# A change to a kernel

A Trainium2 kernel in Tile. Each change is traced through the code before it is run; then its result is given, and at the end why.

## The inputs

From the reference program:

~~~python
D_MODEL = 1024
BATCH = 1
SEQ = 1024
DEPTH = 1
DEC_BATCH = 8
DEC_SEQ = 8
PAST_LEN = 2048
PAGE_SIZE = 128
HEAD_DIM = 64
ATT_WIDTH = D_MODEL // 2
ATT_HEADS = ATT_WIDTH // HEAD_DIM
ATT_KV_HEADS = ATT_HEADS // 4
ATT_GROUP = ATT_HEADS // ATT_KV_HEADS
KV_WIDTH = ATT_KV_HEADS * HEAD_DIM
WINDOW = 128
MLSTM_WIDTH = D_MODEL - ATT_WIDTH
MLSTM_DV = 128
MLSTM_HEADS = MLSTM_WIDTH // MLSTM_DV
MLSTM_DK = MLSTM_DV // 2
MQK_WIDTH = MLSTM_HEADS * MLSTM_DK
MLSTM_CHUNK = 64
MIX_WIDTH = ATT_WIDTH + MLSTM_WIDTH
IN_WIDTH = ATT_WIDTH + 2 * KV_WIDTH + 2 * MQK_WIDTH + 2 * MLSTM_WIDTH + 2 * MLSTM_HEADS
MEM_TOKENS = 256
CROSS_HEADS = 4
CROSS_HEAD_DIM = 64
CROSS_WIDTH = CROSS_HEADS * CROSS_HEAD_DIM
FFN_HIDDEN = -(-(8 * D_MODEL) // (3 * 256)) * 256
FORGET_BIAS = 3.0
EPS = 1e-6
kernel_name = "hymba_swa_sink_mlstm_decoder_step"
~~~

The reference program's inputs, by name, type and shape:

~~~text
x_prompt: float32 [1, 1024, 1024]
x_sample: float32 [8, 8, 1024]
mem_prompt: float32 [1, 256, 1024]
cache_swa_k: float32 [1, 8, 128, 2, 64]
cache_swa_v: float32 [1, 8, 128, 2, 64]
state_mlstm_C: float32 [1, 8, 4, 128, 64]
state_mlstm_n: float32 [1, 8, 4, 64]
state_mlstm_m: float32 [1, 8, 4]
cache_mem_k: float32 [1, 8, 256, 4, 64]
cache_mem_v: float32 [1, 8, 256, 4, 64]
w_in: float32 [1, 1024, 2312]
b_igate: float32 [1, 4]
b_fgate: float32 [1, 4]
attn_sinks: float32 [1, 8]
g_mlstm_head: float32 [1, 512]
w_out: float32 [1, 1024, 1024]
g_mix: float32 [1, 1024]
g_cross: float32 [1, 1024]
g_mem: float32 [1, 1024]
w_cq: float32 [1, 1024, 256]
w_ck: float32 [1, 1024, 256]
w_cv: float32 [1, 1024, 256]
w_co: float32 [1, 256, 1024]
g_ffn: float32 [1, 1024]
w_gate: float32 [1, 1024, 2816]
w_up: float32 [1, 1024, 2816]
w_down: float32 [1, 2816, 1024]
g_final: float32 [1024]
~~~

## The kernel

This version passes the check below. Parts that the changes do not touch are left out, as marked.

~~~python
from contextlib import ExitStack, nullcontext
import numpy as np
import concourse.bass as bass
import concourse.tile as tile
from concourse import mybir
from concourse._compat import with_exitstack
F32 = mybir.dt.float32
F32R = mybir.dt.float32r
AF = mybir.ActivationFunctionType
ALU = mybir.AluOpType
AX = mybir.AxisListType
P = 128
D = 1024
NK = D // P
TP = 1024
TS = 64
T = TP + TS
NB = TP // P
# ... lines 19 to 24 stand in the diff
EPS = 1e-6
NEG = -1.0e30
V_MIX, V_CROSS, V_FFN, V_FIN, V_MEM = 0, 8, 16, 24, 32
V_HEAD, V_BG, V_SINK, V_SROW, V_M0T, V_M0R = 40, 44, 52, 60, 61, 65
V_N = 73
C_ID, C_CAUS, C_CAUSS, C_BM, C_M0, C_M1 = 0, 128, 256, 320, 328, 584
C_N = 840
C_TRI, C_LAST, C_TRIS, C_LASTS = 0, 128, 256, 320
C_GN = 384
@with_exitstack
def tile_hymba_step(
    ctx: ExitStack,
    tc: tile.TileContext,
    xT, memT, win_f, win_a, win_b, wout, wcq, wck, wcv, wco, wgu, wdn,
    vec, cst, cst_g, cst_sw, cst_sel, swa_kT, swa_v, st_C, cm_k, cm_v,
    o_y, o_kp, o_vp, o_Cp, o_mp, o_mk, o_mv, o_ks, o_vs, o_Cs, o_ms,
):
    nc = tc.nc
    V, A, G, TE = nc.vector, nc.scalar, nc.gpsimd, nc.tensor
    kp = ctx.enter_context(tc.tile_pool(name="kp", bufs=1))
    dr = ctx.enter_context(tc.tile_pool(name="dr", bufs=1, space=bass.MemoryType.DRAM))
    mix = ExitStack()
    sl = mix.enter_context(tc.tile_pool(name="sl", bufs=1))
    wp = mix.enter_context(tc.tile_pool(name="wp", bufs=2))
    tp = mix.enter_context(tc.tile_pool(name="tp", bufs=10))
    cp = mix.enter_context(tc.tile_pool(name="cp", bufs=1))
# ... lines 51 to 53 left out
    def slot(tag, shape, dt=F32, name="slot"):
        return (kp if tag in "mzr" else sl).tile([P] + shape, dt, tag=tag, name=name, bufs=BUFS[tag])
# ... lines 56 to 79 left out
    def split(hi, lo, src, scale=None, eng=None):
        if scale is None:
            A.activation(hi, src, AF.Copy)
            (eng or V).tensor_tensor(lo, src, hi.bitcast(F32), ALU.subtract)
        else:
            if eng is V:
                V.tensor_scalar_mul(hi, src, scale)
            else:
                A.activation(hi, src, AF.Copy, scale=scale)
            V.scalar_tensor_tensor(lo, src, scale, hi.bitcast(F32), ALU.mult, ALU.subtract)
    def load_w(src, nk, nf=P, tag=None, eng=None):
        raw = wp.tile([P, nk, nf], F32, tag="wraw", name="wraw", bufs=2)
        for i, a in enumerate(src if isinstance(src, list) else [src]):
            nc.sync.dma_start(raw[:, i * a.shape[1]:(i + 1) * a.shape[1], :], a)
# ... lines 94 to 96 left out
        else:
            hi, lo = slot(tag, [nk, nf], F32R, name="whis"), slot(tag, [nk, nf], F32R, name="wlos")
        split(hi, lo, raw, eng=eng)
        return hi, lo
    def load_ahead(srcs):
        todo, ahead = iter(srcs), []
        def step():
            for src, eng in todo:
                ahead.append(load_w(src, 8, eng=eng))
                break
# ... lines 107 to 113 left out
        mm(out, ahi, blo, False, False, skip)
        return mm(out, alo, bhi, False, stop, skip)
    def gemm_chunk(w, xs, c0, c1, k0=0):
        hi, lo = w
        acc = mmps()
        n = len(xs)
        for k in range(n):
            mm3(acc[:, :c1 - c0], hi[:, k0 + k, :], lo[:, k0 + k, :],
                xs[k][0][:, c0:c1], xs[k][1][:, c0:c1], k == 0, k == n - 1)
        return acc[:, :c1 - c0]
# ... lines 124 to 129 stand in the diff
        xr.append(slot("cm"[k % 2], [T], name="xraw"))
        nc.sync.dma_start(xr[k], xT[k])
        xt = "x" if k < 6 else "z"
        hi, lo = slot(xt, [T], F32R, name="xhi"), slot(xt, [T], F32R, name="xlo")
        split(hi, lo, xr[k], gcol(V_MIX, k), V if k % 2 else A)
        xs.append((hi, lo))
        if k == 0:
            w = load_w(win_f[0], NK)
        if k == 0:
            w1 = load_w(win_f[1], NK)
    nc.sync.dma_start(c, cst)
    sums = []
    for k in range(NK):
        sq = slot("q", [T], name="sq")
        A.activation(sq, xr[k], AF.Square)
        if k % 4 == 0:
            sums.append(sq)
        else:
            (G if k < 4 else V).tensor_tensor(sums[-1], sums[-1], sq, ALU.add)
    rstd = slot("r", [T], name="rstd")
    acc3, acc4 = [scps(), scps(), ops([512])], [mmps() for _ in range(3)]
    for k in range(NK):
        for w_, ac in ((w, acc3), (w1, acc4)):
            for (c0, c1), a in zip(CH, ac):
                last = mm3(a[:, :c1 - c0], w_[0][:, k, :], w_[1][:, k, :],
                           xs[k][0][:, c0:c1], xs[k][1][:, c0:c1], k == 0, k == NK - 1)
    for c0, c1 in CH:
        s_ps = ptps([512])
        with tc.issue_after(last.ins):
            for i in range(2):
                mm(s_ps[:, :c1 - c0], ones, sums[i][:, c0:c1], i == 0, i == 1)
        rstd_from(rstd[:, c0:c1], s_ps[:, :c1 - c0], D)
    kf = slot("q", [T], name="kf")
    kn = cp.tile([P, TS], F32, name="kn")
    khi, klo = slot("c", [T], F32R, name="khi"), slot("c", [T], F32R, name="klo")
    for (c0, c1), a in zip(CH, acc3):
        V.tensor_tensor(kf[:, c0:c1], a[:, :c1 - c0], rstd[:, c0:c1], ALU.mult)
        split(khi[:, c0:c1], klo[:, c0:c1], kf[:, c0:c1])
    M4 = [None] * 4
    M4[2] = slot("m", [T], name="mqk")
    for (c0, c1), a in zip(CH, acc4):
        V.scalar_tensor_tensor(M4[2][:, c0:c1], a[:, :c1 - c0], 0.125, rstd[:, c0:c1], ALU.mult, ALU.mult)
    nc.sync.dma_start(o_kp, kf[:, TP - P:TP])
    V.tensor_copy(kn, kf[:, TP:T])
    rt = small(NB + 1, "rt", 1)
    V.memset(rt, 0.0)
    r_ps = ops([16])
    for b in range(NB + 1):
        m = min(P, T - b * P)
        TE.transpose(r_ps[:m, b:b + 1], rstd[0:1, b * P:b * P + m], ident[0:1, 0:1])
    V.tensor_copy(rt[:, :NB], r_ps[:, :NB])
    V.tensor_copy(rt[:TS, NB:NB + 1], r_ps[:TS, NB:NB + 1])
    vp = slot("c", [NB, P], name="vp")
    vs = cp.tile([TS, P], F32, name="vs")
    gt = small((NB + 1) * 8, "gt", 1)
    G.memset(gt, 0.0)
    gt3 = gt.rearrange("p (b e) -> p b e", e=8)
    mvx = [slot("c", [2, 4, 129], name="mvx") for _ in range(4)]
    mvx.append(cp.tile([P, 1, 4, 129], F32, name="mvs"))
    for i in range(5):
        G.memset(mvx[i][:, :, :, P:P + 1], 1.0)
    def tok_w(src, n, per, tags):
        parts = []
        for k0 in range(0, NK, per):
            tag = tags[k0 // per]
            raw = wp.tile([P, per, n], F32, tag="wraw", name="wrawt", bufs=2)
            nc.sync.dma_start(raw, src[:, k0:k0 + per, :])
            hi, lo = slot(tag[0], [per, n], F32R, name="wthi"), slot(tag[-1], [per, n], F32R, name="wtlo")
            split(hi, lo, raw)
            parts.append((hi, lo))
        return lambda k: (parts[k // per][0][:, k % per, :], parts[k // per][1][:, k % per, :])
    def tok_gemm(w, b, n, src=None):
        src = src or xs
        m = min(P, T - b * P)
        acc = mmps()
        for k in range(NK):
            wh, wl = w(k)
            mm3(acc[:m, :n], src[k][0][:, b * P:b * P + m], src[k][1][:, b * P:b * P + m],
# ... lines 208 to 210 left out
    for b in range(NB + 1):
        acc, m = tok_gemm(wa, b, 264)
        r = rt[:m, b:b + 1]
        if b < NB:
            A.activation(vp[:, b, :], acc[:, 0:P], AF.Copy, scale=r)
        else:
            A.activation(vs, acc[:m, 0:P], AF.Copy, scale=r)
        V.scalar_tensor_tensor(gt3[:m, b, :], acc[:m, P:P + 8], r, vv[:m, V_BG:V_BG + 8],
                               ALU.mult, ALU.add)
        A.activation(mvx[b // 2][:m, b % 2, 0, 0:P], acc[:m, 136:264], AF.Copy, scale=r)
    nc.sync.dma_start(o_vp, vp[:, NB - 1, :])
    wb = tok_w(win_b, 384, 2, ("q", "m", "q", "mc"))
    for b in range(NB + 1):
        acc, m = tok_gemm(wb, b, 384)
# ... lines 225 to 230 stand in the diff
        for i in range(2):
            raw = slot("r", [4, 256], name="memraw")
            nc.sync.dma_start(raw, memT[:, 4 * i:4 * i + 4, :])
            hi, lo = slot("q", [4, 256], F32R, name="memhi"), slot("q", [4, 256], F32R, name="memlo")
            for k in range(4):
                split(hi[:, k, :], lo[:, k, :], raw[:, k, :], gcol(V_MEM, 4 * i + k))
                ms.append((hi[:, k, :], lo[:, k, :]))
            sq = slot("c", [4, 256], name="memsq")
            A.activation(sq, raw, AF.Square)
            for k in range(4):
                if i + k == 0:
                    V.tensor_copy(mss, sq[:, 0, :])
                else:
                    V.tensor_tensor(mss, mss, sq[:, k, :], ALU.add)
        for f in range(2):
# ... lines 246 to 259 left out
            V.tensor_tensor(kvf[:, f, :], acc[:, 0:256], mr, ALU.mult)
            nc.sync.dma_start(o_mk[f], kvf[:, f, :])
        w2 = [load_w(wcv[:, 4 * i:4 * i + 4, :], 4, 256) for i in range(2)]
        for b in range(2):
# ... lines 264 to 268 left out
            A.activation(kvf[:, 2 + b, :], acc[:, 0:256], AF.Copy, scale=mrt[:, b:b + 1])
            nc.sync.dma_start(o_mv[b], kvf[:, 2 + b, :])
    NH = (NB + 1) * 4
# ... lines 272 to 282 left out
    V.scalar_tensor_tensor(ab3, fg, -1.0, fg, ALU.mult, ALU.max)
    e, _ = gtmp(1)
    A.activation(e, ab, AF.Exp, scale=-1.0)
    u, _ = gtmp(2)
    V.tensor_scalar_add(u, e, 1.0)
    d1, _ = gtmp(3)
    V.tensor_scalar_add(d1, u, -1.0)
    V.tensor_tensor(d1, e, d1, ALU.subtract)
    ru, _ = gtmp(4)
    V.reciprocal(ru, u)
    V.tensor_tensor(d1, d1, ru, ALU.mult)
    lnu, _ = gtmp(5)
    A.activation(lnu, u, AF.Ln)
    V.tensor_tensor(d1, d1, lnu, ALU.add)
    lf, lf3 = gtmp(6)
    V.tensor_scalar(lf3, fg, 0.0, None, ALU.min)
    V.tensor_tensor(lf, lf, d1, ALU.subtract)
    NP_ = NB * 4
# ... lines 301 to 303 left out
    bb, _ = gsm("g_b")
# ... lines 305 to 308 left out
    V.tensor_tensor(gg3, gt3[:, :, 0:4], bb.rearrange("p (b h) -> p b h", h=4), ALU.subtract)
# ... lines 310 to 317 left out
    V.reduce_max(gmx, grow, axis=AX.X)
# ... lines 319 to 325 left out
    for h in range(4):
        V.tensor_tensor_scan(mend[:, h::4], glast[:, h::4], blast[:, h::4], 0.0, ALU.max, ALU.add)
# ... lines 328 to 335 left out
    m0b, _ = gsm("g_m0")
# ... lines 337 to 345 left out
    Md = dr.tile([NB, 4 * P], F32, name="Md")
    nc.sync.dma_start(Md.rearrange("b (h t) -> (b h) t", h=4), Mr)
    Mds = dr.tile([1, 4 * TS], F32, name="Mds")
    nc.sync.dma_start(Mds.rearrange("o (h t) -> (o h) t", h=4), Ms)
    Wr, Ws = gr[:NP_, 2], gr[:4, 3, 0:TS]
    A.activation(Wr, Mr, AF.Exp, scale=-1.0, bias=m0r)
    V.tensor_tensor(Ws.rearrange("p (b t) -> p b t", t=8),
                    vv[:4, V_M0R:V_M0R + 8].unsqueeze(2).to_broadcast([4, 8, 8]),
                    Ms.rearrange("p (b t) -> p b t", t=8), ALU.subtract)
    A.activation(Ws, Ws, AF.Exp)
    Wd = dr.tile([NB, 4 * P], F32, name="Wd")
    nc.sync.dma_start(Wd.rearrange("b (h t) -> (b h) t", h=4), Wr)
    Wds = dr.tile([1, 4 * TS], F32, name="Wds")
# ... lines 359 to 362 left out
    Mt, _ = gsm("g_M")
# ... lines 364 to 369 left out
    ML, _ = gsm("g_ML")
# ... lines 371 to 373 left out
    wi, _ = gsm("g_wi")
    V.tensor_tensor(wi, m0b, Mt, ALU.subtract)
    A.activation(wi, wi, AF.Exp)
    wk, _ = gsm("g_wk")
    V.tensor_tensor(wk, gg, ML, ALU.subtract)
    A.activation(wk, wk, AF.Exp)
    wc, _ = gsm("g_wc")
    V.tensor_tensor(wc, m0b, ML, ALU.subtract)
# ... lines 382 to 384 left out
    mt, _ = gsm("g_mt")
    V.tensor_tensor(mt, bb, Mt, ALU.add)
    for b in range(8):
        nc.sync.dma_start(o_ms[b:b + 1, :], mt[b * 8 + 7:b * 8 + 8, NP_:NH])
    emt, _ = gsm("g_em")
    A.activation(emt, mt, AF.Exp, scale=-1.0)
    for i, (wi_, pre) in ((1, (2, 0.125)), (2, (3, None)), (3, (4, None))):
        w = load_w(win_f[wi_], NK)
        t = slot("m", [T], name="mqk")
        M4[(i + 2) % 4] = t
        for c0, c1 in CH:
            acc = gemm_chunk(w, xs, c0, c1)
            if pre is not None:
                V.scalar_tensor_tensor(t[:, c0:c1], acc, pre, rstd[:, c0:c1], ALU.mult, ALU.mult)
            else:
                V.tensor_tensor(t[:, c0:c1], acc, rstd[:, c0:c1], ALU.mult)
# ... lines 401 to 408 left out
    def mlstm_w(src, m):
        wb = tmp([2, m], name="wb")
        for h2 in range(2):
            nc.sync.dma_start(wb[h2 * 64:h2 * 64 + 64],
                              src.rearrange("o (j z t) -> o z j t", z=2, t=m)[:, h2].to_broadcast([64, 2, m]))
        return wb
    def mlstm_head_out(nb, blk, m, c0, junk):
# ... lines 416 to 418 left out
        V.scalar_tensor_tensor(rec[:m], rec[:m], -1.0, rec[:m], ALU.mult, ALU.max)
        V.tensor_tensor(rec[:m], rec[:m], emt[:m, blk * 4:blk * 4 + 4], ALU.max)
        V.reciprocal(rec[:m], rec[:m])
        hh = tmp([4, P], name="hh")
        for z in range(2):
            V.tensor_tensor(hh[:m, z::2], nb[z][:m, :, 0:P],
                            rec[:m, z::2].unsqueeze(2).to_broadcast([m, 2, P]), ALU.mult)
# ... lines 426 to 428 left out
        done = rstd_from(q2[:m], q2[:m], P)
        V.tensor_tensor(hh[:m], hh[:m], q2[:m].unsqueeze(2).to_broadcast([m, 4, P]), ALU.mult)
# ... lines 431 to 433 left out
        for h in range(4):
            A.activation(M4[h][:, c0:c0 + m], ht[:, h, :m], AF.Copy, scale=hg[:, h:h + 1])
        return done
    def mlstm_S(blk, m, c0, bc, caus):
        dd = bc
        G.tensor_tensor(dd[:m], caus.unsqueeze(1).to_broadcast([m, 4, m]), bc[:m], ALU.subtract)
        for h in range(4):
            A.activation(dd[:m, h, :], dd[:m, h, :], AF.Exp, bias=gg[:m, blk * 4 + h:blk * 4 + h + 1])
# ... lines 442 to 445 left out
        S = tmp([4, m], name="S")
        for h2 in range(2):
            V.tensor_tensor(S[:m, h2::2], kq[h2][:m, 0:2 * m].rearrange("p (j t) -> p j t", j=2),
                            dd[:m, h2::2], ALU.mult)
        return S
    def mlstm_kw(blk, m, c0):
# ... lines 452 to 455 left out
        V.tensor_tensor(kw[:m], kt[:m].rearrange("p j (h d) -> p (j h) d", h=2),
                        wk[:m, blk * 4:blk * 4 + 4].unsqueeze(2).to_broadcast([m, 4, 64]), ALU.mult)
        return kw
    def mlstm_sample():
# ... lines 460 to 462 left out
        for i in range(2):
            t = slot("c", [2, 4, 129], name="CS")
            nc.sync.dma_start(t, st_C[:, 2 * i:2 * i + 2])
            CS += [t[:, 0], t[:, 1]]
        S = mlstm_S(NB, TS, TP, bc, c[:TS, C_CAUSS:C_CAUSS + TS])
        wb = mlstm_w(Wds, TS)
        QZ = slot("c", [T], name="QZ")
        G.memset(QZ, 0.0)
        for h in range(4):
            pr = slice((h % 2) * 64, (h % 2) * 64 + 64)
            src = M4[h // 2][pr, TP:T].rearrange("p (a b t) -> p a b t", a=4, b=2)
            for b2 in range(2):
                dst = QZ[b2 * 64:b2 * 64 + 64, h * 256:h * 256 + 320].rearrange("p (a x) -> p a x", x=80)
                V.tensor_tensor(dst[:, :, b2 * 8:b2 * 8 + 8], src[:, :, b2, :],
                                wb[pr, h // 2].rearrange("p (a b t) -> p a b t", a=4, b=2)[:, :, b2, :], ALU.mult)
        kw = mlstm_kw(NB, TS, TP)
        mv = mvx[4][:TS, 0]
        nb, num = mlstm_ps()
        for h in range(4):
            mm(num[h][:TS], S[:TS, h, :], mv[:, h, :], True, False)
            for p in range(4):
                mm(num[h][:TS], QZ[:, h * 256 + p * 64:h * 256 + p * 64 + 64], CS[p][:, h, :], False, p == 3)
        done = mlstm_head_out(nb, NB, TS, TP, S.rearrange("p h t -> p (h t)")[:, 0:P])
# ... lines 486 to 492 left out
        for h in range(4):
            kz = tmp([8, 64], name="kz")
            V.tensor_tensor(kz[:TS], kw[:TS, h:h + 1, :].to_broadcast([TS, 8, 64]),
                            c[:TS, C_BM:C_BM + 8].unsqueeze(2).to_broadcast([TS, 8, 64]), ALU.mult)
            for p2 in range(2):
# ... lines 498 to 500 left out
                for p in (2 * p2, 2 * p2 + 1):
                    V.scalar_tensor_tensor(CS[p][:, h, :], CS[p][:, h, :], wcs[:, p * 4 + h:p * 4 + h + 1],
                                           up[:, (p % 2) * 129:(p % 2) * 129 + 129], ALU.mult, ALU.add)
        for p in range(4):
            nc.sync.dma_start(o_Cs[:, p], CS[p])
        return done
    for blk in range(NB):
        if blk == 4:
            mlstm_sample()
        c0 = blk * P
        bc = tmp([4, P], name="bc")
        nc.sync.dma_start(bc.rearrange("p h t -> p (h t)"), Md[blk:blk + 1, :].to_broadcast([P, 4 * P]))
        S = mlstm_S(blk, P, c0, bc, c[:, C_CAUS:C_CAUS + P])
        kw = mlstm_kw(blk, P, c0)
        mv = mvx[blk // 2][:, blk % 2]
        wb = mlstm_w(Wd[blk:blk + 1, :], P)
        for j in range(2):
            G.tensor_tensor(wb[:, j], M4[j][:, c0:c0 + P], wb[:, j], ALU.mult)
        nb, num = mlstm_ps()
        for j in range(2):
            for h in (2 * j, 2 * j + 1):
                mm(num[h], S[:, h, :], mv[:, h, :], True, False)
            for h in (2 * j, 2 * j + 1):
                pr = slice((h % 2) * 64, (h % 2) * 64 + 64)
                mm(num[h], wb[pr, j], CT[pr, j, :], False, True)
        for j in range(2):
            up = ops([129])
            for h2 in range(2):
                mm(up[h2 * 64:h2 * 64 + 64], kw[:, 2 * j + h2, :], mv[:, 2 * j + h2, :])
# ... lines 530 to 535 stand in the diff
        w = load_w(win_f[5 + j], NK)
        t = slot("q", [T], name="qc")
        qc.append(t)
        for c0, c1 in CH:
            acc = gemm_chunk(w, xs, c0, c1)
            V.tensor_tensor(t[:, c0:c1], acc, rstd[:, c0:c1], ALU.mult)
    nsink = small(8, "nsink", 1)
    V.tensor_scalar_mul(nsink, vv[:, V_SINK:V_SINK + 8], -1.0)
    def softmax_pieces(pieces, mx, nbias, es=None):
        n = len(pieces)
        l = small(4, "l", 2)
        for i, a in enumerate(pieces):
            A.activation(a, a, AF.Exp, scale=0.125, bias=nbias[:, i:i + 1], accum_out=l[:, i:i + 1])
        if es is not None:
            V.tensor_tensor(l[:, 0:n], l[:, 0:n], es, ALU.add)
        V.reciprocal(l[:, 0:n], l[:, 0:n])
        for i, a in enumerate(pieces):
            V.tensor_scalar_mul(a, a, l[:, i:i + 1])
    def swa_sample():
        KT = slot("r", [8, P], name="KT")
# ... lines 556 to 558 left out
        VC = slot("c", [8, P], name="VC")
# ... lines 560 to 563 left out
        msk = [tmp([2, 192], name="msk") for _ in range(2)]
# ... lines 565 to 567 left out
        G.memset(QB, 0.0)
# ... lines 569 to 578 left out
        sp = [tmp([2, 192], name="spS") for _ in range(2)]
        mx = small(4, "mx", 2)
        for p in range(4):
            V.tensor_tensor_reduce(sp[p // 2][:, p % 2, :], sc[p // 2][:, (p % 2) * 192:(p % 2) * 192 + 192],
                                   msk[p // 2][:, p % 2, :], 1.0, -3.0e38, ALU.add, ALU.max, mx[:, p:p + 1])
        sr = vv[:, V_SROW:V_SROW + 1]
        nb_ = small(4, "nb", 2)
        V.tensor_scalar(nb_, mx, 0.125, sr, ALU.mult, ALU.max)
        V.tensor_scalar_mul(nb_, nb_, -1.0)
        es = small(4, "es", 2)
        A.activation(es, nb_, AF.Exp, bias=sr)
        softmax_pieces([sp[p // 2][:, p % 2, :] for p in range(4)], mx, nb_, es)
        PT = [tmp([2, 256], name="PTS") for _ in range(2)]
# ... lines 592 to 607 left out
    def swa_unit(blk, jp):
        k0 = max(0, (blk - 1) * P)
        mask = c[:, C_M0:C_M0 + 256] if blk == 0 else c[:, C_M1:C_M1 + 256]
        qhl = tmp([2, 2, P], F32R, name="qhl")
        qh, ql = qhl[:, 0], qhl[:, 1]
        for j2 in range(2):
            split(qh[:, j2, :], ql[:, j2, :], qc[2 * jp + j2][:, blk * P:blk * P + P])
        sc = [scps(), scps()]
        for j2 in range(2):
            cs = slice(j2 * 256, j2 * 256 + 256)
            for z, (a, b_) in enumerate(((qh, khi), (qh, klo), (ql, khi))):
# ... lines 619 to 621 left out
        sp = [tmp([2, 256], name="sp") for _ in range(2)]
        mx = small(4, "mx", 2)
        for kv in range(2):
            for j2 in range(2):
                i = kv * 2 + j2
                V.tensor_tensor_reduce(sp[kv][:, j2, :], sc[kv][:, j2 * 256:j2 * 256 + 256], mask,
                                       1.0, -3.0e38, ALU.add, ALU.max, mx[:, i:i + 1])
        ns = nsink[:, jp * 4:jp * 4 + 4]
        nb_ = small(4, "nb", 2)
        V.scalar_tensor_tensor(nb_, mx, -0.125, ns, ALU.mult, ALU.min)
        es = small(4, "es", 2)
        V.tensor_tensor(es, nb_, ns, ALU.subtract)
# ... lines 634 to 636 left out
        pp = slot("c", [2, 4, P], name="pp")
        for kb in range(2):
# ... lines 639 to 641 left out
            A.activation(pp[:, kb], pt, AF.Copy)
# ... lines 643 to 646 left out
        for j2 in range(2):
            A.activation(qc[2 * jp + j2][:, blk * P:blk * P + P], o[:, j2], AF.Copy)
    def og(h, next_w):
        w = next_w()
        for c0, c1 in CH:
# ... lines 652 to 654 left out
            V.tensor_tensor(t[:, :n], acc, rstd[:, c0:c1], ALU.mult)
            with tc.issue_after(last_norm.ins):
                A.activation(t[:, :n], t[:, :n], AF.Tanh, scale=0.5)
            V.scalar_tensor_tensor(M4[h][:, c0:c1], t[:, :n], 1.0, M4[h][:, c0:c1], ALU.add, ALU.mult)
            yield
    y = []
    def load_y():
        for k in range(NK):
            t = slot("mz"[k // 4], [T], name="y")
            nc.sync.dma_start(t, xT[k])
            y.append(t)
    class Next:
        def __init__(self, gbase, parts=True, tags="x" * NK, local=False):
            self.g, self.xs, self.ss = gbase, [], slot("r", [T], name="ss")
            self.parts, self.tags, self.local = parts, tags, local
            self.rstd = self.last = None
        def add(self, d, c0, c1, sum_eng=G, last=False):
            if self.parts:
                if len(self.xs) <= d:
                    if self.local:
                        t = slot(self.tags[d], [2, 384], F32R, name="nhl")
                        self.xs.append((t[:, 0], t[:, 1]))
                    else:
                        self.xs.append((slot(self.tags[d], [T], F32R, name="nhi"),
                                        slot(self.tags[d], [T], F32R, name="nlo")))
                cs = slice(0, c1 - c0) if self.local else slice(c0, c1)
                split(self.xs[d][0][:, cs], self.xs[d][1][:, cs], y[d][:, c0:c1], gcol(self.g, d))
            if d == 0:
                A.activation(self.ss[:, c0:c1], y[d][:, c0:c1], AF.Square)
            else:
                if self.parts:
                    sq = tp.tile([P, 384], F32, tag="og", name="sq", bufs=2)
                else:
                    sq = tmp([448], name="sq")
                A.activation(sq[:, :c1 - c0], y[d][:, c0:c1], AF.Square)
                if last:
                    self.last = sq
                else:
                    sum_eng.tensor_tensor(self.ss[:, c0:c1], self.ss[:, c0:c1], sq[:, :c1 - c0], ALU.add)
        def finish(self, chunks):
            if self.rstd is None:
                self.rstd = slot("r", [T], name="rstd")
            for c0, c1 in chunks:
                s_ps = ptps([512])
                mm(s_ps[:, :c1 - c0], ones, self.ss[:, c0:c1], True, self.last is None)
                if self.last is not None:
                    mm(s_ps[:, :c1 - c0], ones, self.last[:, :c1 - c0], False, True)
                self.done = rstd_from(self.rstd[:, c0:c1], s_ps[:, :c1 - c0], D)
    def cat_split(srcs):
        cat = []
        for src in srcs:
            hi, lo = slot("x", [T], F32R, name="chi"), slot("x", [T], F32R, name="clo")
            for c0, c1 in CH:
                split(hi[:, c0:c1], lo[:, c0:c1], src[:, c0:c1])
            cat.append((hi, lo))
        return cat
    def wout_mlstm():
        next_w = load_ahead([(win_f[9 + h], V) for h in range(4)]
                            + [([wout[d + i, :, 4:8, :] for i in range(2)], V) for d in range(0, NK, 2)])
        yield
        for h in range(4):
            yield from og(h, next_w)
        tc.keep_in_program_order(nc.scalar.preload_act_table_set("natural_log_exp_and_others"))
        cat = cat_split(M4)
        load_y()
        for d in range(NK):
            if d % 2 == 0:
                w = next_w()
            for c0, c1 in CH:
                acc = gemm_chunk(w, cat, c0, c1, (d % 2) * 4)
                V.tensor_tensor(y[d][:, c0:c1], y[d][:, c0:c1], acc, ALU.add)
                yield
    fill = wout_mlstm()
    next(fill)
    nfill = [1, 1, 1, 2, 1, 1, 2, 1, 1, 2, 3, 3, 3, 3, 3, 3]
    for u in range(2 * NB):
# ... lines 731 to 736 stand in the diff
        pass
    cat = cat_split(qc)
    nx = Next(V_CROSS, tags="xxxxqqqq", local=True)
    kvhl = slot("c", [4, 256], F32R, name="kvhl")
    kvh, kvl = kvhl[:, 0:2], kvhl[:, 2:4]
    split(kvh, kvl, kvf[:, 0:2])
    xq = [slot("c", [T], name="xq") for _ in range(2)]
    oc = [(slot("c", [T], F32R, name="ohi"), slot("c", [T], F32R, name="olo")) for _ in range(2)]
    QC = []
    att = [([wout[2 * d2 + i, :, 0:4, :] for i in range(2)], G) for d2 in range(4)]
    crq = [(wcq[f], V) for f in range(2)]
    next_w = load_ahead(att + att[:1] + crq + att[1:] + att[:1] + crq + att[1:] + crq)
    def wout_att(d2, c0, c1, parts=True):
        w = next_w()
        for d in (2 * d2, 2 * d2 + 1):
            acc = gemm_chunk(w, cat, c0, c1, (d % 2) * 4)
# ... lines 753 to 758 stand in the diff
            G.memset(QC[0], 0.0)
        for f in range(2):
            w = next_w()
            acc = gemm_chunk(w, nx.xs, 0, c1 - c0)
            if f == 0:
                nx.finish([(c0, c1)])
            V.tensor_tensor(xq[f][:, c0:c1], acc, nx.rstd[:, c0:c1], ALU.mult)
            if c1 == T:
                for h2 in range(2):
                    pr = slice(h2 * 64, h2 * 64 + 64)
                    V.tensor_copy(QC[0][pr, f, :, 2 * f + h2, :],
                                  xq[f][pr, TP:T].rearrange("p (b t) -> p b t", t=8))
    def nmax(dst, src):
        V.tensor_reduce(dst, src, AX.X, ALU.max)
    def cross_unit(pair, f):
# ... lines 774 to 777 left out
        for i in range(2):
            ts = slice(i * P, i * P + P)
            for z, (a, b_) in enumerate(((0, kvh), (0, kvl), (1, kvh))):
# ... lines 781 to 783 left out
        sp = [tmp([2, 256], name="sp") for _ in range(2)]
        for h2 in range(2):
# ... lines 786 to 789 left out
            for i in range(2):
                A.activation(sp[h2][:, i, :], sc[h2][:, i * 256:i * 256 + 256], AF.Exp,
                             scale=0.125, bias=nb_[:, i:i + 1], accum_out=l[:, i:i + 1])
# ... lines 793 to 796 left out
        for kb in range(2):
# ... lines 798 to 802 left out
            A.activation(pp, pt, AF.Copy)
# ... lines 804 to 807 left out
    def cross_sample():
        kts = [slot("x", [2, 2, 256], name="ck") for _ in range(2)]
        vts = [slot("x", [2, 2, 256], name="cv") for _ in range(2)]
        for g in range(2):
# ... lines 812 to 824 left out
            A.activation(sp, sc, AF.Exp, scale=0.125, bias=nb_[:, 0:1], accum_out=l[:, 0:1])
# ... lines 826 to 849 left out
    def load_wo():
        for i in range(2):
            wo.append(load_w(wco[i], NK, tag="q"))
    def co(d, c0, c1):
        acc = gemm_chunk(wo[d // 4], oc, c0, c1, 2 * (d % 4))
        V.tensor_tensor(y[d][:, c0:c1], y[d][:, c0:c1], acc, ALU.add)
    for d2 in range(4):
        wout_att(d2, *CH[0])
    wout_att(0, *CH[1], parts=False)
    cq(*CH[0])
    for d in range(2):
        nx.add(d, *CH[1])
    for f in range(2):
        cross_unit(0, f)
    for d2 in range(1, 4):
        wout_att(d2, *CH[1])
    wout_att(0, *CH[2], parts=False)
    cq(*CH[1])
    for d in range(2):
        nx.add(d, *CH[2])
    for f in range(4):
        cross_unit(1 + f // 2, f % 2)
    for d2 in range(1, 4):
        wout_att(d2, *CH[2])
# ... lines 874 to 878 left out
    rf = slot("r", [T], name="rf")
    yd = dr.tile([2, 4, P, 2, SET], F32, name="yd")
    def ffn_rstd(ci, s_ps):
        ss = rf[:, ci * HC:ci * HC + HC]
        mm(s_ps, ones, ss)
        return rstd_from(ss, s_ps, D)
    for ci, (c0, c1) in enumerate(CX):
        ss = rf[:, c0:c1]
        for d in range(NK):
            co(d, c0, c1)
            if d == 0:
                A.activation(ss, y[d][:, c0:c1], AF.Square)
            else:
                sq = tp.tile([P, 384], F32, tag="og", name="sq", bufs=2)
                A.activation(sq[:, :HC], y[d][:, c0:c1], AF.Square)
                (V if d > 3 else G).tensor_tensor(ss, ss, sq[:, :HC], ALU.add)
            if ci % 2:
                nc.sync.dma_start(yd[ci // 2, d // 2, :, d % 2, :], y[d][:, c1 - SET:c1])
# ... lines 897 to 903 stand in the diff
    hd = dr.tile([2, NP2, P, 4, HC], F32, name="hd")
    def bank(i):
        return fps.tile([P, 512], F32, tag=f"b{i}", name="b")[:, :HC]
    def big(name):
# ... lines 908 to 916 stand in the diff
        e2.tensor_tensor(t4, m2, b21, ALU.subtract)
    def raw(src):
# ... lines 919 to 940 stand in the diff
    def dn_ops(g):
# ... lines 942 to 956 stand in the diff
        for t in todo:
            w = fp.tile([P, 2, 512], F32R, tag="wo", name="wo", bufs=5)
            A.activation(w[:, 0], t, AF.Copy)
            V.tensor_tensor(w[:, 1], t, w[:, 0].bitcast(F32), ALU.subtract)
            ahead.append(w)
            break
    def next_w():
        prep()
        return ahead.pop(0)
    def norm(out, d, z):
        V.scalar_tensor_tensor(out.rearrange("p a c -> p (a c)"), y[d][:, z * SET:z * SET + SET], gcol(V_FFN, d),
                               rf[:, z * SET:z * SET + SET], ALU.mult, ALU.mult)
    def x_first():
        xs = [fp.tile([P, 8, HC], F32, tag="big", name="xs", bufs=8) for _ in range(4)]
        xo = [big("xo") for _ in range(4)]
        for j in range(4):
            norm(xs[j][:, 6:8], j, 0)
            norm(xs[j][:, 4:6], j + 4, 0)
            parts(xo[j], 4, xs[j][:, 4:7])
# ... lines 976 to 982 stand in the diff
        a, b = [y[d].rearrange("p (q c) -> p q c", c=HC) for d in (j, j + 4)]
        norm(a[:, 2:4], j, 1)
        norm(b[:, 2:4], j + 4, 1)
# ... lines 986 to 998 stand in the diff
            return t
        for m in range(2):
            b1 = {z: bank(4 * m + 2 * z) for z in zs}
            kept = {}
            def product(b, i, start, then):
                w = next_w()
                for z in zs:
                    for j in range(4):
# ... lines 1007 to 1012 stand in the diff
                return then
            def result(i, name, scale=1.0):
                def then(z, b):
                    k, h = kept[name, z], S[z][:, i]
                    if m == 0:
                        V.tensor_tensor(h, b, k, ALU.add)
                        A.activation(h, h, AF.Silu, scale=scale)
                    else:
                        V.tensor_tensor(k, b, k, ALU.add)
                        V.scalar_tensor_tensor(h, k, scale, h, ALU.mult, ALU.mult)
                return then
            def last(z, b):
                h = S[z][:, H21]
                if m == 0:
                    A.activation(h, b, AF.Silu, scale=-1.0)
                else:
                    V.scalar_tensor_tensor(h, b, -1.0, h, ALU.mult, ALU.mult)
            def b2():
                return {z: bank(4 * m + 2 * z + 1) for z in zs}
            product(b1, B11, True, save("p1"))
            product(b2(), B21, True, result(H11, "p1"))
# ... lines 1034 to 1058 stand in the diff
            return [bank(i) for i in (4, 5, 0, 3)]
        def product(b, i, start, dd, cc, op=ALU.add, last=False, also=None):
            for q in range(n):
                w = next_w()
                for dp in range(4):
                    mm3(b[dp], w[:, 0, dp * P:dp * P + P], w[:, 1, dp * P:dp * P + P],
                        hs[q][:, 0, i], hs[q][:, 1, i], start and q == 0, q == n - 1, True)
                    if q == n - 1:
                        v = yy[z][dp][:, dd, cc * HC:cc * HC + HC]
                        V.tensor_tensor(v, v, b[dp], op)
# ... lines 1069 to 1076 stand in the diff
        product(b3, N1, True, 1, 1, ALU.subtract)
        product(b1, T3, False, 1, 1, ALU.subtract, last=True)
        product(b3, B22, False, 0, 1, last=True)
        product(b1, T4, False, 1, 0, ALU.subtract, last=True)
    class Final:
        def __init__(self, z):
            self.z, self.n, self.ss = z, [0, 0], [None, None]
        def add(self, d, cc, now=True):
            v = yy[self.z][d // 2][:, d % 2, cc * HC:cc * HC + HC]
            sq = fp.tile([P, HC], F32, tag="kp", name="sq", bufs=5)
            A.activation(sq, v, AF.Square)
            if self.n[cc] == 0:
                self.ss[cc] = sq
            else:
                V.tensor_tensor(self.ss[cc], self.ss[cc], sq, ALU.add)
            self.n[cc] += 1
            if self.n[cc] == NK and now:
                self.out(cc, bank((2, 0)[cc]))
        def out(self, cc, s_ps):
            c0 = self.z * SET + cc * HC
            r = rf[:, c0:c0 + HC]
            mm(s_ps, ones, self.ss[cc])
            rstd_from(r, s_ps, D)
            for dp in range(4):
                for i in range(2):
                    v = yy[self.z][dp][:, i, cc * HC:cc * HC + HC]
# ... lines 1103 to 1134 stand in the diff
    g = np.zeros((P, C_GN), np.float32)
    c[:, C_ID:C_ID + P] = np.eye(P)
    g[:, C_TRI:C_TRI + P] = s[:, None] <= s[None, :]
    g[P - 1, C_LAST:C_LAST + P] = 1.0
    t = np.arange(TS)
    same = (t[:, None] // 8) == (t[None, :] // 8)
    cs = same & (t[:, None] <= t[None, :])
    g[:TS, C_TRIS:C_TRIS + TS] = cs
    g[:TS, C_LASTS:C_LASTS + TS] = same & (t[:, None] % 8 == 7)
    c[:, C_CAUS:C_CAUS + P] = np.where(s[:, None] <= s[None, :], 0.0, NEG)
# ... lines 1145 to 1165 left out
def _pack(i):
# ... lines 1167 to 1185 left out
    def gu(w):
        return w.reshape(2, 4, P, NP2, 2, P).transpose(3, 4, 0, 2, 1, 5)
    g, u = gu(a["w_gate"][0]), gu(a["w_up"][0])
    r["wgu"] = np.ascontiguousarray(np.stack([x[:, f, k] for x in (g, u) for f in range(2) for k in range(2)], 2)
                                    .reshape(NP2, P, 8, 512))
    dn = a["w_down"][0].reshape(NP2, 2, P, 4, 2, P).transpose(0, 4, 1, 2, 3, 5)
    r["wdn"] = np.ascontiguousarray(np.stack([dn[:, d, f] for d in range(2) for f in range(2)], 2)
                                    .reshape(NP2, P, 4, 512))
# ... lines 1194 to 1222 left out
def _unpack(o):
    yy = o["o_y"].reshape(D, T).T
# ... lines 1225 to 1227 left out
    return (
        A_(yy[:TP]).reshape(1, TP, D), A_(yy[TP:]).reshape(8, 8, D),
# ... lines 1230 to 1238 left out
def kernel(**inputs):
    import concourse.bacc as bacc
    from concourse.bass_utils import run_bass_kernel_spmd
# ... lines 1242 to 1250 left out
~~~

## The check

Each version is built for the chip and then run in the instruction-level simulator with its race detector on. The run must end, and the outputs must be finite and agree with the reference within bounds. A version can fail by a data race, a semaphore race, a deadlock, NaN or inf, wrong values, a read of memory that it has not written, or a refusal by the build. The simulator fills memory that was never written with NaN and refuses most reads of bytes that still belong to an earlier tile. Tile gives a tile its slot at its first write; tiles of one tag take their slots in the order in which the code first writes them, while other ready work may be reordered; a deadlock over slots is found when the kernel is built.

## Change 1, to the kernel above

~~~diff
--- before.py
+++ after.py
@@ -19,6 +19,7 @@
 CH = [(0, 384), (384, 768), (768, 1088)]
 FT = 22
 NP2 = FT // 2
+NU = 6
 HC = 272
 SET = 2 * HC
 CX = [(i * HC, i * HC + HC) for i in range(4)]
@@ -124,6 +125,27 @@
     def rstd_from(out, acc, n):
         A.activation(out, acc, AF.Ln, scale=1.0 / n, bias=epsb[:out.shape[0]])
         return A.activation(out, out, AF.Exp, scale=-0.5)
+    sgu = dr.tile([NU, P, 8, 512], F32, name="sgu")
+    def sums_of(a, b):
+        w, t = [x[a:b].rearrange("n p (m e) c -> (n p) m e c", m=2) for x in (wgu, sgu)]
+        r11, r12, r21, r22 = [w[:, :, i] for i in range(4)]
+        s2, s1, s3, s4 = [t[:, :, i] for i in range(4)]
+        return (s1, r21, r22), (s3, r11, r21), (s2, r11, s1), (s4, r12, s2)
+    def make_sums():
+        groups = [sums_of(a, a + 2) for a in range(0, NU, 2)]
+        last = None
+        for i in range(5):
+            for g in groups:
+                if i < 4:
+                    tc.keep_in_program_order(A.dma_start(g[i][0], g[i][1]))
+                if last:
+                    tc.keep_in_program_order(G.dma_start(last[0], last[1], accum_op=ALU.add))
+                if i == 4:
+                    yield
+                    return
+                last = g[i][0], g[i][2]
+                yield
+    presum = make_sums()
     nc.scalar.preload_act_table_set("natural_log_exp_and_others")
     xs, xr = [], []
     for k in range(NK):
@@ -225,6 +247,8 @@
         r = rt[:m, b:b + 1]
         A.activation(mvx[b // 2][:m, b % 2, 1:4, 0:P],
                      acc[:m, 0:384].rearrange("p (h e) -> p h e", h=3), AF.Copy, scale=r)
+        if b == NB:
+            next(presum)
     kvf = slot("c", [4, 256], name="kvf")
     def memory():
         ms, mss = [], tmp([256], name="mss")
@@ -530,6 +554,8 @@
             h = blk * 4 + 2 * j
             V.scalar_tensor_tensor(CT[:, j, :], CT[:, j, :], wc[:, h:h + 1], up, ALU.mult, ALU.add)
         last_norm = mlstm_head_out(nb, blk, P, c0, S[:, 0])
+        if blk % 3 == 1:
+            next(presum)
     nc.sync.dma_start(o_Cp, CT)
     qc = []
     for j in range(4):
@@ -731,6 +757,8 @@
         if u == 0:
             swa_sample()
         swa_unit(u // 2, u % 2)
+        if u % 3 == 0:
+            next(presum)
         for _ in range(nfill[u]):
             next(fill, None)
     for _ in fill:
@@ -753,6 +781,8 @@
             V.tensor_tensor(y[d][:, c0:c1], y[d][:, c0:c1], acc, ALU.add)
             if parts:
                 nx.add(d, c0, c1)
+        if d2 in (1, 3):
+            next(presum, None)
     def cq(c0, c1):
         if c1 == T:
             QC.append(tmp([2, 8, 4, 8], name="QC"))
@@ -897,7 +927,7 @@
         if ci < 2:
             ffn_rstd(ci, ptps([512])[:, :HC])
     mix.close()
-    N1, M2, T3, T4, B21, B22, B11 = range(7)
+    M2, N1, T3, T4, B21, B22, B11 = range(7)
     fp = ctx.enter_context(tc.tile_pool(name="fp", bufs=1, reuse_waits="tile"))
     fps = ctx.enter_context(tc.tile_pool(name="fps", bufs=1, space=bass.MemoryType.PSUM, reuse_waits="tile"))
     sdn = dr.tile([NP2, P, 4, 512], F32, name="sdn")
@@ -908,9 +938,14 @@
         return fp.tile([P, 2, 7, HC], F32R, tag="big", name=name, bufs=8)
     def parts(out, i, src):
         n = src.shape[1]
+        if i == M2:
+            A.activation(out[:, 0, 0:1], src[:, 0:1], AF.Copy, scale=-1.0)
+            V.scalar_tensor_tensor(out[:, 1, 0:1], src[:, 0:1], -1.0, out[:, 0, 0:1].bitcast(F32),
+                                   ALU.mult, ALU.subtract)
+            i, n, src = 1, n - 1, src[:, 1:n]
         A.activation(out[:, 0, i:i + n], src, AF.Copy)
         V.tensor_tensor(out[:, 1, i:i + n], src, out[:, 0, i:i + n].bitcast(F32), ALU.subtract)
-    def diffs(b11, b12, b21, b22, n1, m2, t3, t4, e1=G, e2=G):
+    def diffs(b11, b12, b21, b22, m2, n1, t3, t4, e1=G, e2=G):
         e1.tensor_tensor(n1, b11, b12, ALU.subtract)
         e1.tensor_tensor(t3, b22, b12, ALU.subtract)
         e2.tensor_tensor(m2, n1, b22, ALU.add)
@@ -919,22 +954,26 @@
         t = fp.tile([P, 512], F32, tag="wr", name="wr", bufs=6)
         nc.sync.dma_start(t, src)
         return t
-    def sums(r11, r12, r21, r22, e=V):
+    def sums(r11, r12, r21, r22):
         def new():
             return fp.tile([P, 512], F32, tag="ws", name="ws", bufs=4)
-        s1, m2, s3, s4 = new(), new(), new(), new()
-        e.tensor_tensor(s1, r21, r22, ALU.add)
-        V.scalar_tensor_tensor(m2, s1, -1.0, r11, ALU.mult, ALU.subtract)
-        e.tensor_tensor(s3, r11, r21, ALU.add)
-        V.tensor_tensor(s4, r12, m2, ALU.subtract)
-        return m2, s1, s3, s4
-    def gu_ops(p, zs):
-        for m in range(2):
-            r = [raw(wgu[p, :, 4 * m + i, :]) for i in range(4)]
-            yield r[0]
-            yield r[1]
-            yield from sums(*r, e=V if len(zs) > 1 else G)
-            yield r[3]
+        s1, s2, s3, s4 = new(), new(), new(), new()
+        V.tensor_tensor(s1, r21, r22, ALU.add)
+        V.tensor_tensor(s2, s1, r11, ALU.add)
+        V.tensor_tensor(s3, r11, r21, ALU.add)
+        V.tensor_tensor(s4, r12, s2, ALU.add)
+        return s2, s1, s3, s4
+    def gu_ops(p):
+        for m in (0, 4):
+            if p < NU:
+                for src, i in ((wgu, 0), (wgu, 1), (sgu, 0), (sgu, 1), (sgu, 2), (sgu, 3), (wgu, 3)):
+                    yield raw(src[p, :, m + i, :])
+            else:
+                r = [raw(wgu[p, :, m + i, :]) for i in range(4)]
+                yield r[0]
+                yield r[1]
+                yield from sums(*r)
+                yield r[3]
     def dn_sums(p):
         for i, t in enumerate(sums(*[raw(wdn[p, :, i, :]) for i in range(4)])):
             nc.sync.dma_start(sdn[p, :, i, :], t)
@@ -942,15 +981,18 @@
         for src, i in ((wdn, 0), (wdn, 1), (sdn, 0), (sdn, 1), (sdn, 2), (sdn, 3), (wdn, 3)):
             for p in g:
                 yield raw(src[p, :, i, :])
-    units = ([(p, (z,)) for z in range(2) for p in (0, 1)] + [(p, (0, 1)) for p in range(2, NP2 - 2)]
-             + [(p, (z,)) for z in range(2) for p in (NP2 - 2, NP2 - 1)])
-    downs = [(z, g) for z in range(2) for g in (range(0, 4), range(4, 8), range(8, NP2))]
+    downs = [(0, (0, 1, 2, 3)), (0, (4, 5, 6, 7)), (0, (8, 9, 10)),
+             (1, (7, 8, 9, 10)), (1, (6, 0, 1, 2)), (1, (3, 4, 5))]
     def all_ops():
-        for p, zs in units:
-            yield from gu_ops(p, zs)
-            if zs[-1] == 1:
-                dn_sums(p)
-        for z, g in downs:
+        for p in range(NU):
+            yield from gu_ops(p)
+        dn = iter(range(NP2))
+        for p in range(NU, NP2):
+            yield from gu_ops(p)
+            for _ in range(3 if p == NP2 - 1 else 2):
+                dn_sums(next(dn))
+        for p, (z, g) in zip(range(NU), downs):
+            yield from gu_ops(p)
             yield from dn_ops(g)
     todo, ahead = all_ops(), []
     def prep():
@@ -976,7 +1018,7 @@
         for S in xs:
             diffs(S[:, 6], S[:, 7], S[:, 4], S[:, 5], S[:, 0], S[:, 1], S[:, 2], S[:, 3], G, V)
         for S, t in zip(xs, xo):
-            parts(t, 0, S[:, 0:4])
+            parts(t, M2, S[:, 0:4])
         return xo
     def x_second(j):
         t = big("xo")
@@ -986,13 +1028,14 @@
         parts(t, B11, a[:, 2:3])
         parts(t, B21, b[:, 2:4])
         diffs(a[:, 2], a[:, 3], b[:, 2], b[:, 3], a[:, 0], a[:, 1], b[:, 0], b[:, 1])
-        parts(t, N1, a[:, 0:2])
+        parts(t, M2, a[:, 0:2])
         parts(t, T3, b[:, 0:2])
         return t
     xo = [None, []]
     H21, H22, H11, H12 = range(4)
-    def gate_up(u, p, zs):
-        S = {z: slot("r" if u == 0 else "m", [4, HC], name="h") for z in zs}
+    own = slot("r", [4, HC], name="h")
+    def gate_up(p, zs, S, between=()):
+        between = iter(between)
         def keep(src):
             t = fp.tile([P, HC], F32, tag="kp", name="kp", bufs=5)
             A.activation(t, src, AF.Copy)
@@ -1007,6 +1050,9 @@
                         mm3(b[z], w[:, 0, j * P:j * P + P], w[:, 1, j * P:j * P + P],
                             xo[z][j][:, 0, i], xo[z][j][:, 1, i], start and j == 0, j == 3, True)
                     then(z, b[z])
+                for f in between:
+                    f()
+                    break
             def save(name):
                 def then(z, b):
                     kept[name, z] = keep(b)
@@ -1034,25 +1080,21 @@
             product(b1, M2, False, save("p16"))
             b3 = b2()
             product(b3, N1, True, save("p5"))
-            if u == 0 and m == 0:
-                tc.keep_in_program_order(nc.scalar.preload_act_table_set("natural_log_exp_and_others"))
-                for ci in (2, 3):
-                    ffn_rstd(ci, bank(4 + ci))
             product(b1, T3, False, result(H22, "p5", -1.0))
             product(b3, B22, False, result(H12, "p16"))
             product(b1, T4, False, last)
         for z in zs:
             nc.sync.dma_start(hd[z, p], S[z])
-    def h_parts(z, p, tag):
-        hb, hn = slot(tag, [4, HC], name="hb"), slot(tag, [4, HC], name="hn")
+    def h_parts(z, p):
+        hb, hn = slot("m", [4, HC], name="hb"), slot("m", [4, HC], name="hn")
         nc.sync.dma_start(hb, hd[z, p])
         t = big("ho")
         parts(t, B21, hb[:, 0:3])
         diffs(hb[:, 2], hb[:, 3], hb[:, 0], hb[:, 1], hn[:, 0], hn[:, 1], hn[:, 2], hn[:, 3])
-        parts(t, N1, hn)
+        parts(t, M2, hn)
         return t
     yy = [[None] * 4, [None] * 4]
-    def down(z, hs, done=None, after_first=None):
+    def down(z, hs, done=None):
         n = len(hs)
         b1 = [bank(i) for i in (1, 2, 6, 7)]
         def second():
@@ -1069,8 +1111,6 @@
                         if last and done:
                             done(2 * dp + dd, cc)
         product(b1, B11, True, 0, 0)
-        if after_first:
-            after_first()
         product(second(), B21, True, 0, 0, last=True)
         product(b1, M2, False, 0, 1)
         b3 = second()
@@ -1103,32 +1143,39 @@
                     V.scalar_tensor_tensor(v, v, gcol(V_FIN, 2 * dp + i), r, ALU.mult, ALU.mult)
                 nc.sync.dma_start(o_y[2 * dp:2 * dp + 2, :, c0:c0 + HC].rearrange("d p c -> p d c"),
                                   yy[self.z][dp][:, :, cc * HC:cc * HC + HC])
-    def load_yy(z, tag):
+    def load_yy(z):
         for dp in range(4):
-            yy[z][dp] = slot(tag, [2, SET], name="yy")
+            yy[z][dp] = slot("z", [2, SET], name="yy")
             nc.sync.dma_start(yy[z][dp], yd[z, dp])
+    def second_rstd():
+        tc.keep_in_program_order(nc.scalar.preload_act_table_set("natural_log_exp_and_others"))
+        for ci in (2, 3):
+            ffn_rstd(ci, bank(4 + ci))
     prep()
     xo[0] = x_first()
-    for u, (p, zs) in enumerate(units):
-        gate_up(u, p, zs)
-        if u < 2:
-            xo[1] += [x_second(2 * u), x_second(2 * u + 1)]
-    load_yy(0, "z")
-    hs = [h_parts(0, p, "m") for p in downs[0][1]]
-    tc.keep_in_program_order(nc.scalar.preload_act_table_set("natural_log_exp_and_others"))
+    for p in range(NU):
+        S = own if p == 0 else slot("m", [4, HC], name="h")
+        gate_up(p, (0,), {0: S}, [lambda: None] * 3 + [second_rstd] if p == 0 else ())
+        if p < 4:
+            xo[1].append(x_second(p))
+    for p in range(NU, NP2):
+        gate_up(p, (0, 1), {z: slot("m", [4, HC], name="h") for z in range(2)})
     fin = [Final(0), Final(1)]
-    def first_final():
-        for cc in range(2):
-            fin[0].out(cc, bank((3, 0)[cc]))
+    load_yy(0)
     for i, (z, g) in enumerate(downs):
-        ahead_of = downs[i + 1] if i + 1 < len(downs) else None
-        now, hs = hs, []
-        if ahead_of:
-            hs = [h_parts(ahead_of[0], p, "m" if i < 3 else "z") for p in ahead_of[1]]
+        hs = []
+        between = [lambda p=p: hs.append(h_parts(z, p)) for p in g]
         if i == 3:
-            load_yy(1, "m")
-        down(z, now, (lambda d, cc: fin[0].add(d, cc, False)) if i == 2 else fin[1].add if i == 5 else None,
-             first_final if i == 3 else None)
+            def first_final():
+                tc.keep_in_program_order(nc.scalar.preload_act_table_set("natural_log_exp_and_others"))
+                for cc in range(2):
+                    fin[0].out(cc, bank((5, 0)[cc]))
+                load_yy(1)
+            between.append(first_final)
+        gate_up(i, (1,), {1: own}, between)
+        if i == 5:
+            tc.keep_in_program_order(nc.scalar.preload_act_table_set("natural_log_exp_and_others"))
+        down(z, hs, (lambda d, cc: fin[0].add(d, cc, False)) if i == 2 else fin[1].add if i == 5 else None)
 def _consts():
     s = np.arange(P)
     c = np.zeros((P, C_N), np.float32)
~~~

### Trace

1. Diff hunks in order.
   - `NU = 6`.
   - New DRAM tile `sgu [6,128,8,512]`, with `sums_of` and `make_sums`, which issue copies on the scalar queue and accumulating DMAs on the gpsimd queue.
   - `next(presum)` in the token gemm loop, the mLSTM loop, the `u` loop and `wout_att`.
   - Indices `M2, N1` swapped. `parts` negates slot 0. `diffs` has its arguments reordered.
   - `sums` gives s2 with a plus sign. `gu_ops` reads `sgu` for p < 6.
   - `downs` and `all_ops` reordered. `gate_up` takes `S` and `between`, and `own` sits in tag "r".
   - The second rstd moves to `second_rstd`. `h_parts` uses tag "m", `load_yy` tag "z". The final loop interleaves `gate_up(i, (1,))` with `down`.

2. `make_sums` by hand.
   - Trip i=0, g0: copy s1←r21 for pages 0,1, with no accumulate. Trip i=0, g1: copy, then accumulate r22 into g0's s1. Trip i=2, g0: copy s2←r11, accumulate g2's s3 with r21. Trip i=4, g0: accumulate g2's s4 with s2, yield, return. That makes 13 yields.
   - Calls: 1 at `b == NB`, 3 at blk 1, 4, 7, then 6 at u 0, 3, 6, 9, 12, 15. The ten plain `next` calls cannot run out. `wout_att` offers 6 more (d2 in 1, 3 for three chunks), so all 13 steps are issued before the FFN.

3. Is an accumulate ordered behind its copy? The DMA page of the Trainium skill says an accumulate reads its destination and writes later, so only the semaphore of the earlier DMA orders it. `sgu` is a tile from `dr`, and both DMAs name it, so the tracked write and read-modify-write get a wait. `(s2, r11, s1)` reads s1, whose accumulate stands earlier in program order and is tracked the same way. Accumulation is issued from gpsimd, which that page requires. Runs are 512 floats and the dtype is F32 on both sides. The operands are legal.

4. Do the shapes agree? `"n p (m e) c -> (n p) m e c"` gives [256,2,4,512], and `[:, :, i]` gives [256,2,512] on every side. In `sgu`, element order e = 0..3 is s2, s1, s3, s4. `gu_ops` reads `m + i` with m in (0, 4), in the order r11, r12, s2, s1, s3, s4, r22. The fallback branch yields the same order.

5. Signs. Formerly m2 = -(s1 + r11) and s4 = r12 - m2. Now s2 = s1 + r11 and s4 = r12 + s2, the same s4. The missing minus moves to x: with `i == M2` (0), `parts` writes -src[0] to slot 0, subtracts hi from -src for lo, and then fills 1..n-1. `x_first` passes S[:,0:4] as m2, n1, t3, t4. `x_second` passes a[:,0:2] as m2, n1. `h_parts` passes hn. All agree with `diffs`. Other callers use 4, 6 or 2, never 0 by accident. This is consistent.

6. Weight stream against consumers. Pages 0–5 for z=0, 6–10 for both, then gu(i) followed by `dn_ops(g)`, match `gate_up(i, (1,))` followed by `down`. `dn_sums` runs 2+2+2+2+3 = 11 times, all before the first `dn_ops`. Within `dn_ops`, p follows g, and `hs` is appended in the order of g. "wr" holds four raws of 6, "ws" four of 4.

7. Slots.
   - "big" has 8. xs 4 + xo 4 fit, the xs are freed, and xo[1] grows one at a time. Later xo[1] 4 + hs 4 = 8, the old hs being finished by the preceding `down`.
   - "m": page 0 uses `own`, and `x_second(0)` frees y[0] before page 1 asks for a slot. BUFS is left out, so its exact count cannot be checked.
   - "z": `load_yy(0)` comes after `x_second(3)`. `load_yy(1)` comes after the `out` calls have read and stored yy[0].
   - "kp": entering i=3, two sums of squares are held. p1, p16 and p5 add at most three, which makes 5 of 5 before `first_final` runs.

8. PSUM. In `gate_up(0, (0,))`, m=0 uses banks 0 and 1, and `second_rstd` uses 6 and 7. It runs after the fourth product (N1), as before, and ahead of `x_second(0)`, which needs that half of `rf`. In `gate_up(3, (1,))` with m=0 the banks are 2 and 3, and `first_final` uses 5 and 0. No overlap.

9. When does each `h_parts` run, against the write of its page? `between` is one shared iterator. After each product, `for f in between: f()` followed by `break` takes one entry, so with three pages the entries run after products 0, 1 and 2 of the same `gate_up`. The write is `nc.sync.dma_start(hd[z, p], S[z])`, at the end of `gate_up`, after all 14 products.
   - i=0: pages 0–3 of z=0 were written in the first loop.
   - i=3: z=1, pages 7, 8, 9, 10, written by the joint units 6–10.
   - i=4: z=1, pages 6, 0, 1, 2. Page 6 is joint, and 0, 1, 2 come from `gate_up(0..2, (1,))`.
   - i=5: z=1, g = (3, 4, 5). Pages 3 and 4 come from i=3 and 4.

   Who writes `hd[1, 5]`? The first loop calls `gate_up(5, (0,), ...)`, which writes only `hd[0, 5]`. The joint loop starts at 6. The only writer is `gate_up(5, (1,), {1: own}, between)` itself, at its end.

10. Following that. After product 2 (M2) of m=0, `h_parts(1, 5)` issues `nc.sync.dma_start(hb, hd[z, p])` with z=1, p=5. At that point `own` is only part gate values for m=0, and no DMA has stored it. Tile keeps program order between read and write, so the later store is placed behind this load as a write after read. Waits cannot turn it round, and no cycle forms. The load therefore fetches DRAM bytes of `hd` that nothing has written. `lambda p=p` binds p early, and z is 1 throughout that trip, so the closure does not rescue it.

11. Consequence. The never-written bytes are NaN. `parts(t, B21, hb[:, 0:3])` and `diffs` would spread them into `down(1, hs)` and so into o_y for the second set. Every schedule meets the read, since program order fixes it.

12. Weighing. The presum DMAs, signs, weight order, banks and visible slots close. The unseen "m" count leaves a small chance of an earlier refusal over slots. The certain fault is the load of `hd[1, 5]` ahead of its only store. Its direct form is a read of never-written memory, with NaN as the effect that would otherwise be reported. The forecast is a failure by the unwritten read.

Verdict before the run: it reads memory that it has not written, or goes out of bounds (chance of passing: 4 in 100).

### Result

The version produced NaN or inf.

~~~text
NonfiniteError: hd_6164 has 139264 nan elements, 100%
~~~

## Trying a fix

Steps 9 and 10 found this fault. The message's `hd_6164` is the tile `hd`, and 139264 = 128 * 4 * 272 elements are exactly one page, `hd[1, 5]`, all NaN. The repair must load page 5 after its own `gate_up` has stored it.

~~~diff
--- before.py
+++ after.py
@@ -1165,5 +1165,5 @@
     for i, (z, g) in enumerate(downs):
         hs = []
-        between = [lambda p=p: hs.append(h_parts(z, p)) for p in g]
+        between = [lambda p=p: hs.append(h_parts(z, p)) for p in g if (z, p) != (1, i)]
         if i == 3:
             def first_final():
@@ -1175,4 +1175,5 @@
         gate_up(i, (1,), {1: own}, between)
         if i == 5:
+            hs.append(h_parts(z, i))
             tc.keep_in_program_order(nc.scalar.preload_act_table_set("natural_log_exp_and_others"))
         down(z, hs, (lambda d, cc: fin[0].add(d, cc, False)) if i == 2 else fin[1].add if i == 5 else None)
~~~

The load of `hd[1, 5]` now follows the store that ends `gate_up(5, (1,))`, so Tile makes it wait for that store. Page 5 stays last in `hs`, matching the weights of `dn_ops((3, 4, 5))`. Tiles of tags "m" and "big" keep their order and number, and `h_parts` takes no weights. The main risk is a second fault that the NaN hid, in the last `down` or in the output bounds. A pass is likely. Chance of passing: 87 in 100.

The patched version passed the check.

The run confirms that the message's fault is gone and that no further fault stood behind it in the check; the patched version was not run on a chip. The patch cures the fault with one load moved behind its store. It gives up the placing of page 5's load and `parts` among the products of the last `gate_up`; pages 3 and 4 keep theirs. No other page is loaded ahead of its store.

## Why change 1 failed

The deciding rule is Tile's tracking of dependencies: it keeps a load and a store of the same bytes in the order in which the code writes them, and it cannot move a later store ahead of the load. Before the change the loop over `units` ran every `gate_up`, for both values of z, before the first `h_parts`, so every page of `hd` had been stored.

A chip would be harmed too: the load would fetch old DRAM bytes and spread them into `o_y` (not run).

The trace in hindsight. The forecast was right about the fault, and the message shows how it surfaces. Steps 9 and 10 decided it: step 9 found the single writer of the page, and step 10 placed its load after product M2, ahead of that store. Step 12 was wrong about the form: it says "Its direct form is a read of never-written memory, with NaN as the effect that would otherwise be reported", but the check reported the NaN.

Step 7 could not check the "m" count, which rests on the left-out `BUFS`; the failing version got past the build, so no slot deadlock came first.

To carry over. When a change interleaves the producer of DRAM pages with loads for their consumer, list for each page the call that stores it and check that the store stands before the load in program order, above all for the last trip, whose page may be made by that same call.
